# A change to a kernel

A Trainium2 kernel in Tile for eight cores. Each change is traced through the code before it is run; then its result is given, and at the end why.

## The inputs

From the reference program:

~~~python
D_MODEL = 1024
BATCH = 1
SEQ = 256
DEPTH = 1
RWKV_HEADS = 8
RWKV_HEAD_DIM = 64
RWKV_WIDTH = RWKV_HEADS * RWKV_HEAD_DIM
DECAY_LORA = 64
ICLR_LORA = 64
GATE_LORA = 128
ATTN_HEADS = 8
ATTN_HEAD_DIM = 64
ATTN_WIDTH = ATTN_HEADS * ATTN_HEAD_DIM
MOBA_BLOCK = 256
MOBA_TOP_K = 3
Q_CHUNK = 128
POOL_WINDOWS = (2, 4, 8, 16)
POOL_GROUPS = 4
POOL_GROUP_DIM = 128
POOL_WIDTH = POOL_GROUPS * POOL_GROUP_DIM
N_BRANCH = 3
D_FF = 4 * D_MODEL
RMS_EPS = 1e-6
GN_EPS = 64e-5
NEG_INF = -1e30
RWKV_IN = 3 * RWKV_WIDTH + DECAY_LORA + ICLR_LORA + GATE_LORA
ATTN_IN = 3 * ATTN_WIDTH
GATE_IN = N_BRANCH * D_MODEL
N_IN = RWKV_IN + ATTN_IN + POOL_WIDTH + GATE_IN
kernel_name = 'hybrid_rwkv7_moba_pool_gated_block'
_drawn_inputs = setup_float32
def setup_float32(seed: int = 0) -> dict:
    key = jax.random.key(0)
    ks = jax.random.split(key, 24)
    L, D, W = DEPTH, D_MODEL, RWKV_WIDTH
    nrm = lambda k, s: jax.random.normal(k, s, jnp.float32)
    return {
        'x': nrm(ks[0], (BATCH, SEQ, D)),
        'norm1_g': 1.0 + 0.05 * nrm(ks[1], (L, D)),
        'w_in': nrm(ks[2], (L, D, N_IN)) * D ** -0.5,
        'shift_mu': jax.random.uniform(ks[3], (L, RWKV_IN), jnp.float32),
        'w0': jax.random.uniform(ks[4], (L, W), jnp.float32, minval=-6.0, maxval=-1.0),
        'w_up': nrm(ks[5], (L, DECAY_LORA, W)) * 0.5 * DECAY_LORA ** -0.5,
        'a0': 0.5 * nrm(ks[6], (L, W)),
        'a_up': nrm(ks[7], (L, ICLR_LORA, W)) * 0.5 * ICLR_LORA ** -0.5,
        'g_up': nrm(ks[8], (L, GATE_LORA, W)) * GATE_LORA ** -0.5,
        'k_k': 0.85 + 0.05 * nrm(ks[9], (L, W)),
        'k_a': 1.0 + 0.05 * nrm(ks[10], (L, W)),
        'r_k': 0.1 * nrm(ks[11], (L, RWKV_HEADS, RWKV_HEAD_DIM)),
        'lnx_g': 1.0 + 0.05 * nrm(ks[12], (L, W)),
        'lnx_b': 0.01 * nrm(ks[13], (L, W)),
        'qn_g': 1.0 + 0.05 * nrm(ks[14], (L, ATTN_HEAD_DIM)),
        'kn_g': 1.0 + 0.05 * nrm(ks[15], (L, ATTN_HEAD_DIM)),
        'pool_w': nrm(ks[16], (L, POOL_GROUPS, POOL_GROUP_DIM, POOL_GROUP_DIM)) * POOL_GROUP_DIM ** -0.5,
        'pool_scale': 1.0 + 0.1 * nrm(ks[17], (L, POOL_WIDTH)),
        'w_branch': nrm(ks[18], (L, N_BRANCH, W, D)) * W ** -0.5,
        'w_out': nrm(ks[19], (L, D, D)) * D ** -0.5,
        'norm2_g': 1.0 + 0.05 * nrm(ks[20], (L, D)),
        'w_ff1': nrm(ks[21], (L, D, D_FF)) * D ** -0.5,
        'w_ff2': nrm(ks[22], (L, D_FF, D)) * D_FF ** -0.5,
    }
def setup_float32(seed=0):
    import zlib
    import numpy as np
    out = dict(_drawn_inputs(seed))
    spreads = {}
    factors = {'w_up': 8.0,
     'k_k': 17.884,
     'k_a': 3.54,
     'lnx_g': 4.091,
     'lnx_b': 30.041,
     'qn_g': 8.0,
     'kn_g': 8.0}
    for name, (base, spread) in spreads.items():
        noise = np.random.default_rng([zlib.crc32(name.encode()), seed]).standard_normal(out[name].shape)
        drawn = base * np.exp(spread * noise) if base else spread * noise
        out[name] = __import__('jax').numpy.asarray(drawn.astype(out[name].dtype))
    for name, factor in factors.items():
        out[name] = (out[name] * factor).astype(out[name].dtype)
    return out
def setup_inputs():
    return {k: jnp.asarray(v).astype(jnp.bfloat16) for k, v in setup_float32(0).items()}
~~~

## The kernel

This version passes the check below. Parts that the changes do not touch are left out, as marked.

~~~python
import math
import ml_dtypes
import numpy as np
from concourse import bass, mybir
BF = mybir.dt.bfloat16
F32 = mybir.dt.float32
ALU = mybir.AluOpType
ACT = mybir.ActivationFunctionType
AX = mybir.AxisListType
ENG = mybir.EngineType
G8 = [list(range(8))]
MESH = ("core_a", "core_b", "hbm")
T, D = 256, 1024
C_DECAY = math.exp(-0.5)
def input_shard_spec():
    return {
# ... lines 17 to 19 left out
        "w_up": (None, None, MESH), "a_up": (None, None, MESH), "g_up": (None, None, MESH),
# ... lines 21 to 27 left out
def _tables():
# ... lines 29 to 31 left out
    for c in range(8):
        slope = 2.0 ** (-8.0 * (c + 1) / 8)
        w = (2, 4, 8, 16)[c // 2]
        for b, (tb, sb) in enumerate(((0, 0), (1, 0), (1, 1))):
            t, s = tb * 128 + p, sb * 128 + f
            tab[c, :, b * 128:(b + 1) * 128] = np.where(s <= t, -slope * (t - s), -1e30)
        for b, (sb, tb) in enumerate(((0, 0), (0, 1), (1, 1))):
            s, t = sb * 128 + p, tb * 128 + f
            band = ((s <= t) & (s > t - w)) / np.minimum(t + 1, w)
            tab[c, :, 384 + b * 128:384 + (b + 1) * 128] = band - (s == t)
    return tab.astype(ml_dtypes.bfloat16)
def _masks():
    p = np.arange(128)[:, None]
    f = np.arange(128)[None, :]
    bd = (p // 32) == (f // 32)
    su, sl, iu = p < f, p > f, p <= f
    cen = np.zeros((128, 64))
# ... lines 49 to 68 stand in the diff
                assert step() is not None
            continue
        credit += gap
# ... lines 72 to 81 stand in the diff
        with tc.manual_schedule(engines={ENG.PE, ENG.Activation, ENG.DVE, ENG.SP}):
            _body(tc, nc, ins, outs, sb, pp)
def _body(tc, nc, ins, outs, sb, pp):
    out = outs[0]
    V, S, P, TE, SY = nc.vector, nc.scalar, nc.gpsimd, nc.tensor, nc.sync
    tab_d = nc.inline_tensor(_tables(), name="tab")
    msk_d = nc.inline_tensor(_masks(), name="msk")
    mm = TE.matmul
    def st(name, shape, dt=BF):
        return sb.tile(shape, dt, name=name)
# ... lines 92 to 98 stand in the diff
                                           **({"rearrange": pat} if pat.startswith("R p S") else {"repeat": pat}))
            cc.wait_inc(cc.sems[0], 16, acquire=[dst])
    prA = st("prA", [16, 128])
    prB = st("prB", [16, 128])
    prC = st("prC", [16, 128])
    warm = st("warm", [128, 1], F32)
    V.memset(warm[:], 0.0)
    V.memset(prB[:], 0.0)
    V.memset(prC[:], 0.0)
    x = ins["x"][0]
    xa = [st(f"xa{h}", [128, 1024]) for h in range(2)]
    for h in range(2):
        SY.dma_start(out=xa[h][:], in_=x[h * 128:(h + 1) * 128, :])
    msk = st("msk", [128, 832])
    ident = msk[:, 0:128]
    mu = ins["shift_mu"][0]
    S.dma_start(out=ident, in_=msk_d[:, 0:128])
    S.dma_start(out=prA[8:10, :], in_=mu[1536:1792].rearrange("(a b) -> a b", a=2))
    pid = SY.partition_id()
    win = ins["w_in"][0].rearrange("(k p) c -> p k c", p=128)
    SY.dma_start(out=prA[0:8, :], in_=ins["norm1_g"][0].rearrange("(k p) -> k p", k=8))
    w_lora = st("w_lora", [128, 8, 256])
# ... lines 121 to 144 stand in the diff
    SY.dma_start(out=w_p[:], in_=win[:, :, bass.ds((pid // 2) * 128 + 3328, 128)])
    w_g = [st(f"w_g{n}", [128, 8, 128]) for n in range(3)]
    for n in range(3):
        SY.dma_start(out=w_g[n][:], in_=win[:, :, bass.ds(pid * 128 + 3840 + n * 1024, 128)])
    wbr = ins["w_branch"][0]
    wb_ap = st("wb_ap", [128, 8, 128])
    wb_r = st("wb_r", [64, 8, 128])
    SY.dma_start(out=wb_ap[0:64], in_=wbr[1].rearrange("(r p) c -> p r c", p=64))
    SY.dma_start(out=wb_ap[64:128], in_=wbr[2].rearrange("(r p) c -> p r c", p=64))
    SY.dma_start(out=wb_r[:], in_=wbr[0].rearrange("(r p) c -> p r c", p=64))
    xs = st("xs", [128, 2, 128])
    SY.dma_start(out=xs[:], in_=x.rearrange("(h p) d -> p h d", p=128)[:, :, bass.ds(pid * 128, 128)])
    w_o = st("w_o", [128, 8, 128])
    SY.dma_start(out=w_o[:], in_=ins["w_out"][0].rearrange("(r p) c -> p r c", p=128))
    w_f1 = st("w_f1", [128, 8, 512])
    SY.dma_start(out=w_f1[:], in_=ins["w_ff1"][0].rearrange("(r p) c -> p r c", p=128))
    w_f2 = st("w_f2", [128, 4, 1024])
    SY.dma_start(out=w_f2[:], in_=ins["w_ff2"][0].rearrange("(j p) c -> p j c", p=128))
    S.activation(out=warm[:], in_=warm[:], func=ACT.Exp)
    ones = st("ones", [128, 256])
    V.memset(ones[:], 1.0)
    mhalf = st("mhalf", [128, 4], F32)
    V.memset(mhalf[:], -0.5)
    xnT = st("xnT", [128, 8, 256])
    ssq = st("ssq", [128, 4], F32)
    rstd = st("rstd", [128, 2], F32)
    junk = st("junk", [128, 512])
    junk2 = st("junk2", [128, 512])
    xn = [st(f"xn{h}", [128, 1024]) for h in range(2)]
    pfA = st("pfA", [128, 16], F32)
# ... lines 175 to 187 stand in the diff
            prow(prC, row, ins[n][0], P)
        prow(prC, 0, ins["r_k"][0, 0], P)
        prow(prC, 3, ins["pool_scale"][0], P, lo=64)
        prow(prC, 4, ins["norm2_g"][0], P, n=128)
        for i, n in enumerate(("lnx_g", "lnx_b")):
# ... lines 193 to 219 stand in the diff
        for _ in proj_steps(t_, w, lo, n):
            pass
    def shift_mix(m, p_, n, om, muc):
        S.activation(out=m[:], in_=p_[:], func=ACT.Copy, scale=om)
        V.scalar_tensor_tensor(out=m[:, 1:256], in0=p_[:, 0:255], scalar=muc, in1=m[:, 1:256], op0=ALU.mult, op1=ALU.add)
    hB = st("hB", [64, 8], F32)
    dB = st("dB", [64, 8], F32)
    hC = st("hC", [128, 8], F32)
    rkc = st("rkc", [64, 1])
    R = {}
    yap = st("yap", [128, 256])
    yapg = st("yapg", [128, 8, 256])
    gates = [st(f"gate{n}", [128, 256]) for n in range(3)]
    m12 = st("m12", [128, 256])
    id2 = st("id2", [128, 128])
    g1l = st("g1l", [128, 2, 64])
    g2l = st("g2l", [128, 2, 64])
    r_ = st("r_", [64, 256])
    k2 = st("k2", [64, 256])
    v_ = st("v_", [64, 256])
    vc = st("vc", [128, 2, 64])
# ... lines 241 to 252 stand in the diff
        V.tensor_scalar(out=dB[:, 0:2], in0=hB[:, 0:2], scalar1=0.5, scalar2=None, op0=ALU.mult)
        V.tensor_scalar(out=dB[:, 2:5], in0=hB[:, 2:5], scalar1=-1.0, scalar2=1.0, op0=ALU.mult, op1=ALU.add)
# ... lines 255 to 277 stand in the diff
        V.tensor_scalar(out=eb[:, 1:2], in0=cs[:, 127:128], scalar1=-0.5 * C_DECAY, scalar2=None, op0=ALU.mult)
        av = st("av", [64, 256])
        P.tensor_scalar(out=av[:], in0=tha[:], scalar1=0.5, scalar2=0.5, op0=ALU.mult, op1=ALU.add)
# ... lines 281 to 286 stand in the diff
        ep = st("ep", [64, 257])
        V.memset(ep[:, 0:1], 0.0)
        en = st("en", [64, 256])
        S.activation(out=ep[:, 1:257], in_=cs[:], func=ACT.Exp, scale=-0.5 * C_DECAY, bias=eb[:, 0:1])
        S.activation(out=en[:], in_=cs[:], func=ACT.Exp, scale=0.5 * C_DECAY, bias=eb[:, 1:2])
        kr2 = st("kr2", [128, 2], F32)
        V.tensor_scalar(out=kr2[:], in0=kn2[:], scalar1=1e-24, scalar2=None, op0=ALU.max)
        V.reciprocal(out=kr2[:], in_=kr2[:])
        kdg = st("kdg", [128, 2, 128])
        for b in range(2):
# ... lines 297 to 306 stand in the diff
        V.scalar_tensor_tensor(out=ar[:, 0, :], in0=k_[:], scalar=dB[:, 5:6], in1=ep[:, 0:256], op0=ALU.mult,
# ... lines 308 to 315 stand in the diff
        for c in range(2):
            t_ = ps(f"pmn{c}", [128, 2, 128])
            mm(t_[:, 0, :], lhsT=b_t[:, h2[c]], rhs=a_t[:, h2[c]], start=True, stop=True)
            mm(t_[:, 1, :], lhsT=a_t[:, h2[c]], rhs=b_t[:, h2[c]], start=True, stop=True)
            pmn.append(t_)
        for c in range(2):
            MN[c] = st(f"MN0_{c}", [128, 2, 128])
            V.tensor_tensor(out=MN[c][:], in0=pmn[c][:], in1=msk[:, 128:384].rearrange("p (b f) -> p b f", b=2),
                            op=ALU.mult)
            Y[c] = st(f"Y0_{c}", [128, 128])
            V.tensor_tensor(out=Y[c][:], in0=MN[c][:, 0, :], in1=ident, op=ALU.add)
        yield 400
        def square(j, c):
            t_ = ps(f"psq{j}_{c}", [128, 2, 128])
            m, n = MN[c][:, 0, :], MN[c][:, 1, :]
            mm(t_[:, 1, :], lhsT=m, rhs=n, start=True, stop=True)
            nw = st(f"MN{j}_{c}", [128, 2, 128])
            if j < 4:
                mm(t_[:, 0, :], lhsT=n, rhs=m, start=True, stop=True)
                S.activation(out=nw[:], in_=t_[:], func=ACT.Copy)
            else:
                S.activation(out=nw[:, 1, :], in_=t_[:, 1, :], func=ACT.Copy)
            MN[c] = nw
        def grow(j, c):
            t_ = ps(f"pY{j}_{c}", [128, 128])
            mm(t_[:], lhsT=MN[c][:, 1, :], rhs=Y[c][:], start=True, stop=True)
            nw = st(f"Y{j}_{c}", [128, 128])
            V.tensor_tensor(out=nw[:], in0=t_[:], in1=Y[c][:], op=ALU.add)
            Y[c] = nw
        square(1, 0)
        square(1, 1)
        for c in range(2):
            No[c] = st(f"No{c}", [128, 128])
            V.tensor_tensor(out=No[c][:], in0=pmn[c][:, 1, :], in1=msk[:, 384:512], op=ALU.mult)
        V.scalar_tensor_tensor(out=r_[:, 1:256], in0=p_r[:, 0:255], scalar=hB[:, 2:3], in1=r_[:, 1:256], op0=ALU.mult,
# ... lines 351 to 365 stand in the diff
            old = MN[c]
            square(3, c)
# ... lines 368 to 374 stand in the diff
        t_ = ps("pak0", [128, 2, 128])
        mm(t_[:], lhsT=k_t[:, h2[0]], rhs=ar[:, :, h2[0]], start=True, stop=True)
        V.tensor_tensor(out=akq[0][:], in0=t_[:], in1=msk[:, 512:768].rearrange("p (b f) -> p b f", b=2), op=ALU.mult)
        for c in range(2):
            old = MN[c]
            square(4, c)
# ... lines 381 to 387 stand in the diff
        S.activation(out=vc[:], in_=pvc[:], func=ACT.Copy)
        grow(4, 0)
        grow(4, 1)
        wv0 = st("wv0", [128, 64])
        pw0 = ps("pw0", [128, 64])
        mm(pw0[:], lhsT=akq[0][:, 0, :], rhs=vc[:, 0, :], start=True, stop=True)
        S.activation(out=wv0[:], in_=pw0[:], func=ACT.Copy)
# ... lines 395 to 401 stand in the diff
            mm(t_[:, 0, :], lhsT=Y[c][:], rhs=No[c][:], start=True, stop=True)
            mm(t_[:, 1, :], lhsT=No[c][:], rhs=Y[c][:], start=True, stop=True)
            g_ = st(f"GG{c}", [128, 2, 128])
            S.activation(out=g_[:], in_=t_[:], func=ACT.Copy)
            GG.append(g_)
        gmat(0)
        pt0 = ps("pt0", [128, 64])
        mm(pt0[:], lhsT=Y[0][:], rhs=wv0[:], start=True, stop=True)
        tv0 = st("tv0", [128, 64])
# ... lines 411 to 417 stand in the diff
        pt1 = ps("pt1", [128, 64])
        mm(pt1[:], lhsT=GG[0][:, 1, :], rhs=tv0[:], start=True, stop=True)
        S.activation(out=G2T[:], in_=pG2[:], func=ACT.Copy)
        tv1 = st("tv1", [128, 64])
        V.tensor_tensor(out=tv1[:], in0=pt1[:], in1=tv0[:], op=ALU.add)
        V.tensor_tensor(out=GI1[:], in0=GG[1][:, 1, :], in1=ident, op=ALU.add)
        qb = st("qb", [128, 2, 128])
        pqb = ps("pqb", [128, 2, 128])
# ... lines 426 to 432 stand in the diff
        mm(pt2[:], lhsT=G2T[:], rhs=tv1[:], start=True, stop=True)
        u0 = st("u0", [128, 64])
        V.tensor_tensor(out=u0[:], in0=pt2[:], in1=tv1[:], op=ALU.add)
        pS1 = ps("pS1", [128, 128])
        mm(pS1[:], lhsT=GG[1][:, 0, :], rhs=GG[1][:, 1, :], start=True, stop=True)
        S1 = st("S1", [128, 128])
        V.tensor_tensor(out=S1[:], in0=pS1[:], in1=GI1[:], op=ALU.add)
        off = st("off", [128, 4, 128])
        poff = ps("poff", [128, 4, 128])
        mm(poff[:, 0:2, :], lhsT=k_t[:, h2[0]], rhs=ar[:, :, h2[1]], start=True, stop=True)
        mm(poff[:, 2:4, :], lhsT=b_t[:, h2[0]], rhs=ar[:, :, h2[1]], start=True, stop=True)
        S.activation(out=off[:], in_=poff[:], func=ACT.Copy)
# ... lines 445 to 447 left out
        R["yrg"] = [st(f"yrg{h}", [64, 8, 128]) for h in range(2)]
        def norm_a(c):
            osq = st(f"osq{c}", [128, 64])
            S.activation(out=osq[:], in_=po[c][:], func=ACT.Square, scale=0.125, accum_out=ov[:, c:c + 1])
            V.tensor_scalar(out=ov[:, c:c + 1], in0=ov[:, c:c + 1], scalar1=64e-5, scalar2=None, op0=ALU.add)
            P.tensor_tensor(out=ov[:, c:c + 1], in0=ov[:, c:c + 1], in1=mhalf[:, 0:1], op=ALU.pow)
        def norm_b(c):
            y1 = st(f"y1_{c}", [128, 64])
            V.scalar_tensor_tensor(out=y1[:], in0=po[c][:], scalar=ov[:, c:c + 1], in1=g1l[:, c, :], op0=ALU.mult,
                                   op1=ALU.mult)
            pyr = ps(f"pyr{c}", [64, 128])
            mm(pyr[:], lhsT=g2l[:, c, :], rhs=ident, start=True, stop=False)
            mm(pyr[:], lhsT=y1[:], rhs=ident, start=False, stop=True)
# ... lines 461 to 467 stand in the diff
        mm(pw1[:], lhsT=akq[1][:, 0, :], rhs=vc[:, 1, :], start=True, stop=False)
        mm(pw1[:], lhsT=off[:, 0, :], rhs=vc[:, 0, :], start=False, stop=False)
        mm(pw1[:], lhsT=off[:, 2, :], rhs=u0[:], start=False, stop=True)
        Z1 = st("Z1", [128, 128])
        S.activation(out=Z1[:], in_=pZ[:], func=ACT.Copy)
        wv1 = st("wv1", [128, 64])
        V.tensor_copy(out=wv1[:], in_=pw1[:])
        po[1] = ps("po1", [128, 64])
# ... lines 476 to 482 stand in the diff
        V.tensor_copy(out=tv3[:], in_=pt3[:])
        yield "g2l"
        norm_b(0)
        pt4 = ps("pt4", [128, 64])
# ... lines 487 to 501 stand in the diff
        S.activation(out=xg[:], in_=xg[:], func=ACT.Tanh, scale=0.5)
        yield 50
        V.tensor_scalar(out=xg[:], in0=xg[:], scalar1=0.5, scalar2=0.5, op0=ALU.mult, op1=ALU.add)
        ppC = fs("ppC", [128, 5], BF)
        TE.transpose(out=ppC[:], in_=prC[0:5, :], identity=ident[0:5, 0:5])
        V.tensor_copy(out=hC[:, 0:5], in_=ppC[:])
        V.tensor_copy(out=rkc[:], in_=ppC[0:64, 0:1])
        V.tensor_scalar(out=hC[:, 5:6], in0=hC[:, 4:5], scalar1=0.5, scalar2=None, op0=ALU.mult)
        V.tensor_scalar(out=id2[:], in0=ident, scalar1=2.0, scalar2=None, op0=ALU.mult)
        yield 100
        pg = fs("pg", [128, 2, 64])
        for b in range(2):
            mm(pg[:, b, :], lhsT=xg[:, h2[b]], rhs=g_up[:], start=True, stop=True)
        yield 100
# ... lines 516 to 534 stand in the diff
        V.tensor_tensor(out=g2l[:], in0=g2l[:], in1=gt_[:], op=ALU.mult)
        R["g2l"] = True
    def attention():
        ptok = fs("ptok", [128, 2, 192])
# ... lines 539 to 546 stand in the diff
        qj = st("qj", [128, 64])
        for h in range(2):
            for i in range(2):
                S.activation(out=qj[:], in_=ptok[:, h, i * 64:(i + 1) * 64], func=ACT.Square, scale=0.125,
                             accum_out=qss[:, h, i:i + 1])
            yield 50
        qsf = qss[:].rearrange("p a b -> p (a b)")
        V.tensor_scalar(out=qsf, in0=qsf, scalar1=1e-6, scalar2=None, op0=ALU.add)
        P.tensor_tensor(out=qsf, in0=qsf, in1=mhalf[:], op=ALU.pow)
        yield 300
        yield 300
        pqt = fs("pqt", [64, 2, 256], BF)
# ... lines 559 to 563 left out
        for h in range(2):
            for i in range(2):
                TE.transpose(out=pqt[:, i, h2[h]], in_=tok[:, h, i * 64:(i + 1) * 64], identity=ident)
        yield 200
        qk_n = st("qk_n", [64, 2, 256])
        for i in range(2):
            S.activation(out=qk_n[:, i, :], in_=pqt[:, i, :], func=ACT.Copy, scale=hC[0:64, 1 + i:2 + i])
# ... lines 571 to 573 left out
        pl, lg, mx, pe, sm, ptp = ({} for _ in range(6))
        for h in range(2):
            n = 128 * (h + 1)
            pl[h] = fs(f"pl{h}", [128, n])
            mm(pl[h][:], lhsT=qk_n[:, 0, h2[h]], rhs=qk_n[:, 1, 0:n], start=True, stop=True)
# ... lines 579 to 585 left out
        for h in range(2):
# ... lines 587 to 589 left out
            S.activation(out=pe[h][:], in_=lg[h][:], func=ACT.Exp, bias=mx[h][:], accum_out=sm[h][:])
# ... lines 591 to 595 left out
        for h in range(2):
            n = 128 * (h + 1)
            ptp = fs(f"ptp{h}", [128, n], BF)
            for b in range(h + 1):
                TE.transpose(out=ptp[:, b * 128:(b + 1) * 128], in_=pe[h][:, b * 128:(b + 1) * 128], identity=ident)
            yield 100
            S.activation(out=pT[:, h * 128:h * 128 + n], in_=ptp[:], func=ACT.Copy)
            yield 50
        pya = fs("pya", [64, 256])
        mm(pya[:, 0:128], lhsT=va[:, 0, :], rhs=pT[:, 0:128], start=True, stop=True)
        mm(pya[:, 128:256], lhsT=va[:, 0, :], rhs=pT[:, 128:256], start=True, stop=False)
        mm(pya[:, 128:256], lhsT=va[:, 1, :], rhs=pT[:, 256:384], start=False, stop=True)
        yield 200
# ... lines 609 to 614 stand in the diff
                mm(pu[:, h, :], lhsT=xnT[:, k, h2[h]], rhs=w_p[:, k, :], start=(k == 0), stop=(k == 7))
                if k % 4 == 3:
                    yield 220
        us = st("us", [128, 2, 128])
        S.activation(out=us[:], in_=pu[:], func=ACT.Copy)
        yield 100
        pd = fs("pd", [128, 256])
        mm(pd[:, 0:128], lhsT=us[:, 0, :], rhs=tab[:, 384:512], start=True, stop=True)
        mm(pd[:, 128:256], lhsT=us[:, 0, :], rhs=tab[:, 512:640], start=True, stop=False)
        mm(pd[:, 128:256], lhsT=us[:, 1, :], rhs=tab[:, 640:768], start=False, stop=True)
        yield 160
        dT = st("dT", [128, 256])
        V.tensor_copy(out=dT[:], in_=pd[:])
        yield 100
        pyp = fs("pyp", [128, 256])
        mm(pyp[64:128, :], lhsT=pool_w[:], rhs=dT[:], start=True, stop=True)
        yield 100
# ... lines 632 to 646 stand in the diff
        for i, lo in ((0, 0), (1, 64)):
            pb_ = fs(f"pb{i}", [128, 256])
            for r in range(8):
                mm(pb_[:], lhsT=wb_ap[lo:lo + 64, r, :], rhs=yapg[lo:lo + 64, r, :], start=(r == 0), stop=(r == 7))
                if r % 2:
                    yield 214
            m_ = st(f"mb{i}", [128, 256])
# ... lines 654 to 660 stand in the diff
        for r in range(8):
            mm(pbr[:], lhsT=wb_r[:, r, :], rhs=R["yrg"][h][:, r, :], start=(r == 0), stop=(r == 7))
        m0 = st(f"m0_{h}", [128, 128])
        V.scalar_tensor_tensor(out=m0[:], in0=gates[0][:, h2[h]], scalar=1.0, in1=pbr[:], op0=ALU.add, op1=ALU.mult)
        mg = st(f"mg{h}", [128, 128])
        V.tensor_tensor(out=mg[:], in0=m0[:], in1=m12[:, h2[h]], op=ALU.add)
        mgg[h] = st(f"mgg{h}", [128, 8, 128])
        bcast("mg", mgg[h][:], mg[:], 8, f"e2{h}")
        px[h] = ps(f"px{h}", [128, 128])
        mm(px[h][:], lhsT=xs[:, h, :], rhs=id2[:], start=True, stop=False)
    def wout(h):
# ... lines 672 to 674 left out
        V.tensor_scalar(out=x1g[:], in0=px[h][:], scalar1=hC[:, 5:6], scalar2=None, op0=ALU.mult)
        x1gg[h] = st(f"x1gg{h}", [128, 8, 128])
        bcast("x1", x1gg[h][:], x1g[:], 8, f"e3{h}")
    def x1tok(h):
        px2 = fs(f"px2_{h}", [128, 128])
# ... lines 680 to 682 left out
        V.scalar_tensor_tensor(out=x1t[h][:], in0=px2[:], scalar=0.5, in1=xs[:, h, :], op0=ALU.mult, op1=ALU.add)
        jk = st(f"jk{h}", [128, 128])
        sq2[h] = st(f"sq2{h}", [128, 1], F32)
        S.activation(out=jk[:], in_=x1t[h][:], func=ACT.Square, scale=1.0 / 32, accum_out=sq2[h][:])
# ... lines 687 to 690 left out
        V.tensor_reduce(out=s2[h][:], in_=sq2g[:].rearrange("p r o -> p o r"), axis=AX.X, op=ALU.add)
        V.tensor_scalar(out=s2[h][:], in0=s2[h][:], scalar1=1e-6, scalar2=None, op0=ALU.add)
        V.reciprocal(out=s2[h][:], in_=s2[h][:])
    def ffn(h):
        act = []
        pf2 = [ps(f"pf2_{h}_{q}", [128, 4, 128]) for q in range(2)]
# ... lines 697 to 699 left out
        for j in range(4):
            pz = fs(f"pz{h}_{j}", [128, 128])
            for r in range(8):
                mm(pz[:], lhsT=w_f1[:, r, j * 128:(j + 1) * 128], rhs=x1gg[h][:, r, :], start=(r == 0), stop=(r == 7))
            rl = st(f"rl{h}_{j}", [128, 128])
            S.activation(out=rl[:], in_=pz[:], func=ACT.Relu)
            aj = st(f"aj{h}_{j}", [128, 128])
# ... lines 707 to 713 left out
        V.tensor_copy(out=fp[:, 4:8, :], in_=pf2[1][:])
        S.activation(out=fp[:, 0:4, :], in_=pf2[0][:], func=ACT.Copy)
        fg[h] = st(f"fg{h}", [128, 8, 128])
        bcast("ff", fg[h][:], fp[:], 8, f"e5{h}", "R p S f -> S p R f")
    def final(h):
        pfin = ps(f"pfin{h}", [128, 128])
        for r in range(8):
            mm(pfin[:], lhsT=ident, rhs=fg[h][:, r, :], start=(r == 0), stop=(r == 7))
        of = st(f"of{h}", [128, 128])
        V.scalar_tensor_tensor(out=of[:], in0=pfin[:], scalar=s2[h][:], in1=x1t[h][:], op0=ALU.mult, op1=ALU.add)
        ofg = st(f"ofg{h}", [128, 8, 128])
# ... lines 725 to 738 stand in the diff
~~~

## The check

Each version is built for the chip and then run in the instruction-level simulator with its race detector on. The run must end, and the outputs must be finite and agree with the reference within bounds. A version can fail by a data race, a semaphore race, a deadlock, NaN or inf, wrong values, a read of memory that it has not written, or a refusal by the build. The simulator fills memory that was never written with NaN and refuses most reads of bytes that still belong to an earlier tile. Tile gives a tile its slot at its first write; tiles of one tag take their slots in the order in which the code first writes them, while other ready work may be reordered; a deadlock over slots is found when the kernel is built.

## Change 1, to the kernel above

~~~diff
--- before.py
+++ after.py
@@ -49,20 +49,26 @@
     cen[:64] = np.eye(64) - 1.0 / 64
     parts = [np.eye(128), 1.0 * (su & bd), 1.0 * (sl & bd), 1.0 * (sl & ~bd), 1.0 * su, 1.0 * iu, cen]
     return np.concatenate(parts, axis=1).astype(ml_dtypes.bfloat16)
-def _interleave(main, fillers, done):
+def _interleave(main, fillers, done, idle):
     fillers = list(fillers)
-    credit, turn = 0, 0
+    turn = 0
     def step():
         nonlocal turn
-        while fillers:
+        tried = 0
+        while fillers and tried < len(fillers):
             turn %= len(fillers)
             try:
                 cost = next(fillers[turn])
-                turn += 1
-                return cost
             except StopIteration:
                 fillers.pop(turn)
+                tried = 0
+                continue
+            turn += 1
+            if cost is not None:
+                return cost
+            tried += 1
         return None
+    credit = 0
     for gap in main:
         if isinstance(gap, str):
             while gap not in done:
@@ -72,10 +78,13 @@
         while credit > 0:
             cost = step()
             if cost is None:
+                idle(credit)
+                credit = 0
                 break
             credit -= cost
     while step() is not None:
         pass
+    assert not fillers
 def kernel(tc, ins, outs):
     nc = tc.nc
     with tc.sbuf_pool(name="sb", bufs=1) as sb, tc.psum_pool(name="ps", bufs=8) as pp:
@@ -92,7 +101,16 @@
     def ps(name, shape, dt=F32):
         return pp.tile(shape, dt, name=name, tag="m", bufs=5)
     def fs(name, shape, dt=F32):
-        return pp.tile(shape, dt, name=name, tag="f", bufs=3)
+        return pp.tile(shape, dt, name=name, tag="f", bufs=2)
+    zz = st("zz", [128, 256])
+    V.memset(zz[:], 0.0)
+    wps = pp.tile([128, 256], F32, name="wps", tag="w", bufs=1)
+    def idle(ns):
+        n = int(ns * 2.4) // 128
+        while n > 0:
+            w = 256 if n > 1 else 128
+            mm(wps[:, 0:w], lhsT=zz[:, 0:128], rhs=zz[:, 0:w], start=True, stop=True)
+            n -= w // 128
     def bcast(name, dst, src, n, stream, pat="R p f -> S p R f"):
         with tc.collective(replica_groups=G8, shared_outs=[dst], sems=1, stream=stream) as cc:
             cc.remote_dma_broadcast_einops(dst, src, remote_sem=cc.sems[0],
@@ -121,24 +139,24 @@
     SY.dma_start(out=w_lora[:], in_=win[:, :, 1536:1792])
     def prow(t_, row, ap, eng=SY, lo=0, n=64):
         eng.dma_start(out=t_[row:row + 1, lo:lo + n], in_=ap.unsqueeze(0))
+    w_r, w_k, w_v = (st(f"w_{n}", [128, 8, 64]) for n in "rkv")
+    SY.dma_start(out=w_k[:], in_=win[:, :, bass.ds(pid * 64 + 512, 64)])
     prow(prB, 0, ins["w0"][0])
     prow(prB, 1, ins["a0"][0])
     w_up = st("w_up", [128, 64])
     SY.dma_start(out=w_up[0:64, :], in_=ins["w_up"][0])
     SY.dma_start(out=w_up[64:128, :], in_=ins["a_up"][0])
     SY.dma_start(out=prB[2:5, 0:64], in_=mu[0:1536].rearrange("(i c) -> i c", i=3)[:, bass.ds(pid * 64, 64)])
-    w_r, w_k, w_v = (st(f"w_{n}", [128, 8, 64]) for n in "rkv")
-    SY.dma_start(out=w_k[:], in_=win[:, :, bass.ds(pid * 64 + 512, 64)])
     prow(prB, 5, ins["k_k"][0])
     prow(prB, 6, ins["k_a"][0])
     SY.dma_start(out=w_r[:], in_=win[:, :, bass.ds(pid * 64, 64)])
     SY.dma_start(out=w_v[:], in_=win[:, :, bass.ds(pid * 64 + 1024, 64)])
+    w_at = st("w_at", [128, 8, 192])
+    for i, o in enumerate((1792, 2304, 2816)):
+        SY.dma_start(out=w_at[:, :, i * 64:(i + 1) * 64], in_=win[:, :, bass.ds(pid * 64 + o, 64)])
     SY.dma_start(out=msk[:, 128:832], in_=msk_d[:, 128:832])
     g_up = st("g_up", [128, 64])
     SY.dma_start(out=g_up[:], in_=ins["g_up"][0])
-    w_at = st("w_at", [128, 8, 192])
-    for i, o in enumerate((1792, 2304, 2816)):
-        SY.dma_start(out=w_at[:, :, i * 64:(i + 1) * 64], in_=win[:, :, bass.ds(pid * 64 + o, 64)])
     tab = st("tab", [128, 768])
     SY.dma_start(out=tab[:], in_=tab_d[bass.ds(pid, 1)].rearrange("o p f -> (o p) f"))
     w_p = st("w_p", [128, 8, 128])
@@ -175,13 +193,38 @@
     omA = st("omA", [128, 2], F32)
     g1b = st("g1b", [128, 8])
     pows = []
-    for h in range(2):
+    idle(20 * 107)
+    def sumsq(h):
         S.activation(out=junk[:], in_=xa[h][:, 0:512], func=ACT.Square, scale=1.0 / 32, accum_out=ssq[:, 2 * h:2 * h + 1])
         V.scalar_tensor_tensor(out=junk2[:], in0=xa[h][:, 512:1024], scalar=1.0 / D, in1=xa[h][:, 512:1024],
                                op0=ALU.mult, op1=ALU.mult, accum_out=ssq[:, 2 * h + 1:2 * h + 2])
+    def rs(h):
         V.scalar_tensor_tensor(out=rstd[:, h:h + 1], in0=ssq[:, 2 * h:2 * h + 1], scalar=1e-6,
                                in1=ssq[:, 2 * h + 1:2 * h + 2], op0=ALU.add, op1=ALU.add)
         pows.append(P.tensor_tensor(out=rstd[:, h:h + 1], in0=rstd[:, h:h + 1], in1=mhalf[:, 0:1], op=ALU.pow))
+    def scale_x(h):
+        for q in range(2):
+            V.tensor_scalar(out=xn[h][:, q * 512:(q + 1) * 512], in0=xa[h][:, q * 512:(q + 1) * 512],
+                            scalar1=rstd[:, h:h + 1], scalar2=None, op0=ALU.mult)
+    def flip_x(h):
+        hs = slice(h * 128, (h + 1) * 128)
+        tp = [ps(f"tp{h}_{q}", [128, 4, 128], BF) for q in range(2)]
+        for k in range(8):
+            TE.transpose(out=tp[k // 4][:, k % 4, :], in_=xn[h][:, k * 128:(k + 1) * 128], identity=ident)
+        for k in (5, 6, 7):
+            S.activation(out=xnT[:, k, hs], in_=tp[1][:, k - 4, :], func=ACT.Copy, scale=pfA[:, k:k + 1])
+        V.tensor_tensor(out=xnT[:, 0:4, hs], in0=tp[0][:], in1=g1b[:, 0:4].unsqueeze(2).to_broadcast([128, 4, 128]),
+                        op=ALU.mult)
+        V.tensor_scalar(out=xnT[:, 4, hs], in0=tp[1][:, 0, :], scalar1=pfA[:, 4:5], scalar2=None, op0=ALU.mult)
+    sumsq(0)
+    rs(0)
+    sumsq(1)
+    ppA = ps("ppA", [128, 10], BF)
+    TE.transpose(out=ppA[:], in_=prA[0:10, :], identity=ident[0:10, 0:10])
+    S.activation(out=pfA[:, 0:10], in_=ppA[:], func=ACT.Copy)
+    V.tensor_copy(out=g1b[:], in_=ppA[:, 0:8])
+    scale_x(0)
+    rs(1)
     with tc.issue_after(pows[1].ins):
         lnx = st("lnx", [128, 2, 64])
         for row, n in ((1, "qn_g"), (2, "kn_g")):
@@ -193,27 +236,13 @@
             P.dma_start(out=lnx[:, i, :], in_=ins[n][:, :].to_broadcast([128, 64]))
         pool_w = st("pool_w", [128, 64])
         P.dma_start(out=pool_w[:], in_=ins["pool_w"][0, 0])
-    ppA = ps("ppA", [128, 10], BF)
-    TE.transpose(out=ppA[:], in_=prA[0:10, :], identity=ident[0:10, 0:10])
-    S.activation(out=pfA[:, 0:10], in_=ppA[:], func=ACT.Copy)
-    V.tensor_copy(out=g1b[:], in_=ppA[:, 0:8])
-    for h in range(2):
-        tp = ps(f"tp{h}", [128, 8, 128], BF)
-        for q in range(2):
-            V.tensor_scalar(out=xn[h][:, q * 512:(q + 1) * 512], in0=xa[h][:, q * 512:(q + 1) * 512],
-                            scalar1=rstd[:, h:h + 1], scalar2=None, op0=ALU.mult)
-            for k in range(4 * q, 4 * q + 4):
-                TE.transpose(out=tp[:, k, :], in_=xn[h][:, k * 128:(k + 1) * 128], identity=ident)
-        hs = slice(h * 128, (h + 1) * 128)
-        V.tensor_tensor(out=xnT[:, 0:4, hs], in0=tp[:, 0:4, :], in1=g1b[:, 0:4].unsqueeze(2).to_broadcast([128, 4, 128]),
-                        op=ALU.mult)
-        for k in (4, 5, 6):
-            S.activation(out=xnT[:, k, hs], in_=tp[:, k, :], func=ACT.Copy, scale=pfA[:, k:k + 1])
-        V.tensor_scalar(out=xnT[:, 7, hs], in0=tp[:, 7, :], scalar1=pfA[:, 7:8], scalar2=None, op0=ALU.mult)
+    flip_x(0)
+    scale_x(1)
+    flip_x(1)
     V.tensor_scalar(out=omA[:], in0=pfA[:, 8:10], scalar1=-1.0, scalar2=1.0, op0=ALU.mult, op1=ALU.add)
     def proj_steps(t_, w, lo, n, step=8):
         for k in range(8):
-            mm(t_[:], lhsT=w[:, k, lo:lo + n], rhs=xnT[:, k, :], start=(k == 0), stop=(k == 7))
+            mm(t_, lhsT=w[:, k, lo:lo + n], rhs=xnT[:, k, :], start=(k == 0), stop=(k == 7))
             if k % step == step - 1:
                 yield 107 * step
     def proj(t_, w, lo, n):
@@ -241,12 +270,12 @@
     h2 = (slice(0, 128), slice(128, 256))
     def rwkv():
         p_wa = ps("p_wa", [128, 256])
-        proj(p_wa, w_lora, 0, 128)
-        ppB = fs("ppB", [128, 7], BF)
+        proj(p_wa[:], w_lora, 0, 128)
+        ppB = ps("ppB", [128, 7], BF)
         xwa = st("xwa", [128, 256])
         shift_mix(xwa, p_wa, 128, omA[:, 0:1], pfA[:, 8:9])
         p_k = ps("p_k", [64, 256])
-        proj(p_k, w_k, 0, 64)
+        proj(p_k[:], w_k, 0, 64)
         TE.transpose(out=ppB[:], in_=prB[0:7, :], identity=ident[0:7, 0:7])
         S.activation(out=xwa[0:64, :], in_=xwa[0:64, :], func=ACT.Tanh)
         V.tensor_copy(out=hB[:, 0:7], in_=ppB[0:64, :])
@@ -255,23 +284,24 @@
         V.tensor_scalar(out=dB[:, 5:6], in0=hB[:, 5:6], scalar1=-1.0, scalar2=None, op0=ALU.mult)
         V.tensor_scalar(out=dB[:, 6:7], in0=hB[:, 6:7], scalar1=0.5, scalar2=None, op0=ALU.mult)
         V.tensor_scalar(out=dB[:, 7:8], in0=hB[:, 6:7], scalar1=-0.5, scalar2=1.0, op0=ALU.mult, op1=ALU.add)
-        za = ps("za", [64, 256])
-        mm(za[:], lhsT=w_up[64:128, :], rhs=xwa[64:128, :], start=True, stop=True)
-        zw = ps("zw", [64, 256])
-        mm(zw[:], lhsT=w_up[0:64, :], rhs=xwa[0:64, :], start=True, stop=True)
+        za_, zw_ = ps("za", [64, 256]), ps("zw", [64, 256])
+        zw, za = zw_[:], za_[:]
+        mm(za, lhsT=w_up[64:128, :], rhs=xwa[64:128, :], start=True, stop=True)
+        mm(zw, lhsT=w_up[0:64, :], rhs=xwa[0:64, :], start=True, stop=True)
         k_ = st("k_", [64, 256])
         S.activation(out=k_[:], in_=p_k[:], func=ACT.Copy, scale=dB[:, 3:4])
         V.scalar_tensor_tensor(out=k_[:, 1:256], in0=p_k[:, 0:255], scalar=hB[:, 3:4], in1=k_[:, 1:256],
                                op0=ALU.mult, op1=ALU.add)
         thw = st("thw", [64, 256], F32)
-        S.activation(out=thw[:], in_=zw[:], func=ACT.Tanh, scale=0.5, bias=dB[:, 0:1])
+        S.activation(out=thw[:], in_=zw, func=ACT.Tanh, scale=0.5, bias=dB[:, 0:1])
         tha = st("tha", [64, 256])
-        S.activation(out=tha[:], in_=za[:], func=ACT.Tanh, scale=0.5, bias=dB[:, 1:2])
+        S.activation(out=tha[:], in_=za, func=ACT.Tanh, scale=0.5, bias=dB[:, 1:2])
         ksq = st("ksq", [64, 256])
         S.activation(out=ksq[:], in_=k_[:], func=ACT.Square, scale=hB[:, 5:6])
         cs = st("cs", [64, 256], F32)
         V.tensor_tensor_scan(out=cs[:], data0=thw[:], data1=ones[0:64, :], initial=0.0, op0=ALU.add, op1=ALU.add)
-        p_r = ps("p_r", [64, 256])
+        prv = ps("prv", [64, 2, 256])
+        p_r, p_v = prv[:, 0, :], prv[:, 1, :]
         proj(p_r, w_r, 0, 64)
         eb = st("eb", [64, 2], F32)
         V.tensor_scalar(out=eb[:, 0:1], in0=cs[:, 127:128], scalar1=0.5 * C_DECAY, scalar2=None, op0=ALU.mult)
@@ -281,6 +311,7 @@
         kf = st("kf", [64, 256])
         P.tensor_scalar(out=kf[:], in0=tha[:], scalar1=dB[:, 6:7], scalar2=dB[:, 7:8], op0=ALU.mult, op1=ALU.add)
         P.tensor_tensor(out=k2[:], in0=k_[:], in1=kf[:], op=ALU.mult)
+        yield 300
         kn2 = ps("kn2", [128, 2])
         for b in range(2):
             mm(kn2[:, b:b + 1], lhsT=ksq[:, h2[b]], rhs=ones[0:64, 0:1], start=True, stop=True)
@@ -297,10 +328,10 @@
             V.tensor_scalar(out=kdg[:, b, :], in0=ident, scalar1=kr2[:, b:b + 1], scalar2=None, op0=ALU.mult)
         ka = st("ka", [64, 256])
         V.scalar_tensor_tensor(out=ka[:], in0=k_[:], scalar=hB[:, 5:6], in1=av[:], op0=ALU.mult, op1=ALU.mult)
+        yield 400
         pkr = ps("pkr", [64, 256])
         for b in range(2):
             mm(pkr[:, h2[b]], lhsT=ones[:, 0:64], rhs=kdg[:, b, :], start=True, stop=True)
-        p_v = ps("p_v", [64, 256])
         proj(p_v, w_v, 0, 64)
         ar = st("ar", [64, 2, 256])
         bk = st("bk", [64, 2, 256])
@@ -308,8 +339,8 @@
                                op1=ALU.mult)
         V.tensor_tensor(out=ka[:], in0=pkr[:], in1=ka[:], op=ALU.mult)
         V.tensor_tensor(out=bk[:, 0, :], in0=ka[:], in1=en[:], op=ALU.mult)
-        S.activation(out=r_[:], in_=p_r[:], func=ACT.Copy, scale=dB[:, 2:3])
-        yield 400
+        S.activation(out=r_[:], in_=p_r, func=ACT.Copy, scale=dB[:, 2:3])
+        yield 900
         a_t, r_t, b_t, k_t = ar[:, 0, :], ar[:, 1, :], bk[:, 0, :], bk[:, 1, :]
         MN, No, Y = [None, None], [None, None], [None, None]
         pmn = []
@@ -351,15 +382,15 @@
                                op1=ALU.add)
         V.tensor_tensor(out=k_t, in0=k2[:], in1=en[:], op=ALU.mult)
         V.tensor_tensor(out=r_t, in0=r_[:], in1=ep[:, 1:257], op=ALU.mult)
-        yield 300
+        yield 400
         for c in range(2):
             grow_old = MN[c]
             square(2, c)
             new, MN[c] = MN[c], grow_old
             grow(1, c)
             MN[c] = new
-            yield 200
-        S.activation(out=v_[:], in_=p_v[:], func=ACT.Copy, scale=dB[:, 4:5])
+            yield 400
+        S.activation(out=v_[:], in_=p_v, func=ACT.Copy, scale=dB[:, 4:5])
         V.scalar_tensor_tensor(out=v_[:, 1:256], in0=p_v[:, 0:255], scalar=hB[:, 4:5], in1=v_[:, 1:256], op0=ALU.mult,
                                op1=ALU.add)
         for c in range(2):
@@ -368,7 +399,7 @@
             new, MN[c] = MN[c], old
             grow(2, c)
             MN[c] = new
-            yield 200
+            yield 400
         R["kr"] = True
         akq = [st(f"akq{c}", [128, 2, 128]) for c in range(2)]
         pak = []
@@ -381,7 +412,7 @@
             new, MN[c] = MN[c], old
             grow(3, c)
             MN[c] = new
-            yield 150
+            yield 400
         pvc = ps("pvc", [128, 2, 64])
         for b in range(2):
             mm(pvc[:, b, :], lhsT=v_[:, h2[b]], rhs=msk[0:64, 768:832], start=True, stop=True)
@@ -395,7 +426,7 @@
         t_ = ps("pak1", [128, 2, 128])
         mm(t_[:], lhsT=k_t[:, h2[1]], rhs=ar[:, :, h2[1]], start=True, stop=True)
         V.tensor_tensor(out=akq[1][:], in0=t_[:], in1=msk[:, 512:768].rearrange("p (b f) -> p b f", b=2), op=ALU.mult)
-        yield 200
+        yield 400
         GG = []
         def gmat(c):
             t_ = ps(f"pG{c}", [128, 2, 128])
@@ -411,7 +442,7 @@
         V.tensor_copy(out=tv0[:], in_=pt0[:])
         gmat(1)
         GI1 = st("GI1", [128, 128])
-        yield 250
+        yield 400
         pG2 = ps("pG2_0", [128, 128])
         mm(pG2[:], lhsT=GG[0][:, 0, :], rhs=GG[0][:, 1, :], start=True, stop=True)
         G2T = st("G2T", [128, 128])
@@ -426,7 +457,7 @@
         for c in range(2):
             mm(pqb[:, c, :], lhsT=b_t[:, h2[c]], rhs=r_t[:, h2[c]], start=True, stop=True)
         V.tensor_tensor(out=qb[:], in0=pqb[:], in1=msk[:, 640:768].unsqueeze(1).to_broadcast([128, 2, 128]), op=ALU.mult)
-        yield 100
+        yield 400
         po = [ps("po0", [128, 64]), None]
         mm(po[0][:], lhsT=akq[0][:, 1, :], rhs=vc[:, 0, :], start=True, stop=False)
         pt2 = ps("pt2", [128, 64])
@@ -461,7 +492,7 @@
             V.tensor_copy(out=yr[c][:], in_=pyr[:])
             bcast("yr", R["yrg"][c][:], yr[c][:], 8, f"e1{c}")
         norm_a(0)
-        yield 100
+        yield 400
         pZ = ps("pZ", [128, 128])
         mm(pZ[:], lhsT=GG[1][:, 0, :], rhs=S1[:], start=True, stop=True)
         pw1 = ps("pw1", [128, 64])
@@ -476,7 +507,7 @@
         mm(po[1][:], lhsT=off[:, 1, :], rhs=vc[:, 0, :], start=True, stop=False)
         mm(po[1][:], lhsT=akq[1][:, 1, :], rhs=vc[:, 1, :], start=False, stop=False)
         mm(po[1][:], lhsT=off[:, 3, :], rhs=u0[:], start=False, stop=False)
-        yield 100
+        yield 400
         pt3 = ps("pt3", [128, 64])
         mm(pt3[:], lhsT=Y[1][:], rhs=wv1[:], start=True, stop=True)
         tv3 = st("tv3", [128, 64])
@@ -487,15 +518,15 @@
         mm(pt4[:], lhsT=Z1[:], rhs=tv3[:], start=True, stop=True)
         u1 = st("u1", [128, 64])
         V.tensor_tensor(out=u1[:], in0=pt4[:], in1=tv3[:], op=ALU.add)
-        yield 200
+        yield 400
         mm(po[1][:], lhsT=qb[:, 1, :], rhs=u1[:], start=False, stop=True)
         norm_a(1)
         yield 600
         norm_b(1)
-        yield 300
+        yield 400
     def gate_bonus():
         p_xg = fs("p_xg", [128, 256])
-        yield from proj_steps(p_xg, w_lora, 128, 128, 2)
+        yield from proj_steps(p_xg[:], w_lora, 128, 128, 2)
         xg = st("xg", [128, 256])
         shift_mix(xg, p_xg, 128, omA[:, 1:2], pfA[:, 9:10])
         yield 50
@@ -516,19 +547,24 @@
         gt_ = st("gt_", [128, 2, 64])
         S.activation(out=gt_[:], in_=pg[:], func=ACT.Copy)
         P.tensor_tensor(out=g1l[:], in0=gt_[:], in1=lnx[:, 0, :].unsqueeze(1).to_broadcast([128, 2, 64]), op=ALU.mult)
+        R["gt"] = gt_
+    def bonus():
+        gt_ = R["gt"]
         while "kr" not in R:
-            yield 100
+            yield None
         rk = st("rk", [64, 256])
         P.tensor_tensor(out=rk[:], in0=r_[:], in1=k2[:], op=ALU.mult)
         yield 100
         pbo = fs("pbo", [128, 2])
+        for b in range(2):
+            mm(pbo[:, b:b + 1], lhsT=rk[:, h2[b]], rhs=rkc[:], start=True, stop=True)
+        bo = st("bo", [128, 2], F32)
+        V.tensor_copy(out=bo[:], in_=pbo[:])
+        yield 50
         pvt = fs("pvt", [128, 2, 64], BF)
         for b in range(2):
             TE.transpose(out=pvt[:, b, :], in_=v_[:, h2[b]], identity=ident[0:64, 0:64])
-            mm(pbo[:, b:b + 1], lhsT=rk[:, h2[b]], rhs=rkc[:], start=True, stop=True)
-        yield 150
-        bo = st("bo", [128, 2], F32)
-        V.tensor_copy(out=bo[:], in_=pbo[:])
+        yield 100
         for b in range(2):
             V.scalar_tensor_tensor(out=g2l[:, b, :], in0=pvt[:, b, :], scalar=bo[:, b:b + 1], in1=lnx[:, 1, :],
                                    op0=ALU.mult, op1=ALU.add)
@@ -539,8 +575,8 @@
         for h in range(2):
             for k in range(8):
                 mm(ptok[:, h, :], lhsT=xnT[:, k, h2[h]], rhs=w_at[:, k, :], start=(k == 0), stop=(k == 7))
-                if k % 2:
-                    yield 170
+                if k % 4 == 3:
+                    yield 340
         tok = st("tok", [128, 2, 192])
         V.tensor_copy(out=tok[:], in_=ptok[:])
         qss = st("qss", [128, 2, 2], F32)
@@ -609,6 +645,7 @@
         S.activation(out=yap[0:64, :], in_=pya[:], func=ACT.Copy)
         R["attn"] = True
     def pool_gates():
+        yield from gate_bonus()
         pu = fs("pu", [128, 2, 128])
         for h in range(2):
             for k in range(8):
@@ -632,15 +669,13 @@
         V.tensor_scalar(out=yap[64:128, :], in0=pyp[64:128, :], scalar1=hC[64:128, 3:4], scalar2=None, op0=ALU.mult)
         for n in (1, 2, 0):
             pgt = fs(f"pgt{n}", [128, 256])
-            yield from proj_steps(pgt, w_g[n], 0, 128, 2)
+            yield from proj_steps(pgt[:], w_g[n], 0, 128, 2)
             S.activation(out=gates[n][:], in_=pgt[:], func=ACT.Tanh, scale=0.5)
+            if n == 1:
+                yield from bonus()
         while "attn" not in R:
-            yield 100
+            yield None
         bcast("yap", yapg[:], yap[:], 8, "e0")
-        R["e0"] = True
-    def branches():
-        while "e0" not in R:
-            yield 100
         for _ in range(8):
             yield 200
         ms = []
@@ -654,7 +689,7 @@
             V.scalar_tensor_tensor(out=m_[:], in0=gates[1 + i][:], scalar=1.0, in1=pb_[:], op0=ALU.add, op1=ALU.mult)
             ms.append(m_)
         V.tensor_tensor(out=m12[:], in0=ms[0][:], in1=ms[1][:], op=ALU.add)
-    _interleave(rwkv(), [gate_bonus(), attention(), pool_gates(), branches()], R)
+    _interleave(rwkv(), [attention(), pool_gates()], R, idle)
     px, mgg, x1gg, x1t, s2, fg, sq2 = {}, {}, {}, {}, {}, {}, {}
     def branch(h):
         pbr = ps(f"pbr{h}", [128, 128])
@@ -725,14 +760,18 @@
         bcast("of", ofg[:], of[:], 8, f"e6{h}")
         SY.dma_start(out=out[0, h * 128:(h + 1) * 128, :], in_=ofg[:].rearrange("p r d -> p (r d)"))
     branch(0)
+    idle(800)
     branch(1)
+    idle(800)
     wout(0)
     x1tok(0)
     wout(1)
     x1tok(1)
     norm2(0)
+    idle(500)
     ffn(0)
     norm2(1)
     ffn(1)
+    idle(300)
     final(0)
     final(1)
~~~

### Trace

1. The diff in order, without judgement.
- `_interleave` gains `idle`; a filler may yield `None`, and the end gains `assert not fillers`.
- Tag `f` goes from 3 to 2 slots. `zz` [128,256], `wps` (tag `w`, 1 slot) and `idle` are new.
- Weight DMAs are reordered on SP.
- The norm prologue is split into `sumsq`, `rs`, `scale_x` and `flip_x`; `tp` becomes two [128,4,128] tiles per half. The `issue_after` block now precedes `ppA`'s old place.
- `proj_steps` takes an AP; `ppB` moves to tag `m`; `p_r` and `p_v` share `prv` [64,2,256].
- Yield costs change, and two yields move into the early part of `rwkv`.
- `bonus` is split off; four fillers become two.
- `idle` calls are added in the tail.

2. PSUM space. `m` has 5, `f` has 2 and `w` has 1, so 8 banks, the number the Trainium skill gives per partition. `prv` takes 2*256*4 = 2048 bytes per partition, exactly one bank. Each `tp` takes 4*128*2 = 1024 bytes and is padded to a bank. `zz` adds 512 bytes of SBUF. No space fault here.

3. `idle`. `V.memset(zz[:], 0.0)` covers all 256 columns before any use. `idle(20 * 107)`: 2140*2.4 = 5136, //128 = 40, so 20 matmuls of width 256. With n = 1 the width is 128 and `w // 128` = 1, so the loop ends. Every matmul is `start=True` on `wps`, all from PE, and nobody reads `wps`. Both operands are bf16 in SBUF. Legal.

4. Prologue: who writes what before it is read? `sumsq(0)` writes `ssq` columns 0 and 1, `rs(0)` reads them and gives `rstd` column 0; `scale_x(0)` reads that. `rs(1)` follows `sumsq(1)` and precedes `scale_x(1)`. `pows[1]` exists when `tc.issue_after(pows[1].ins)` runs. `pfA` and `g1b` are written before `flip_x(0)`. In `flip_x`, k = 0..3 go through DVE, 4 through DVE, and 5, 6, 7 through ACT with `tp[1]` indices 1, 2, 3: all eight planes of `xnT` for both halves. ACT and DVE both read `tp[1]`; Tile orders two engines on one bank of a tensor. The DVE order is scale 0, flip 0, scale 1, flip 1; flip 0 needs only transposes of `xn[0]`, so no cycle.

5. `m` slots by hand. `ppA`, `tp0_0`, `tp0_1`, `tp1_0`, `tp1_1` make five. `p_wa` is the sixth and takes `ppA`'s slot, whose readers were traced earlier. `p_k` and `ppB` need the `tp0` tiles, also read earlier. At `zw` the live tiles are `p_wa`, `p_k`, `ppB`, `za`, `zw`: five at most. `prv` can use `p_wa`'s slot, read in `shift_mix`. Later `prv`, `pmn0`, `pmn1`, `psq1_0`, `psq1_1` make five, with `kn2` and `pkr` already read by earlier instructions. After that `prv` replaces what were two tiles. This closes.

6. Does `p_v`'s first matmul spoil `p_r` in the shared bank? The Trainium skill's PSUM page says `first_mm` clears bits over the bank and written quadrants, not data. `p_r`'s group has ended at k = 7 before `proj(p_v, w_v, 0, 64)` starts, and no later matmul adds to `p_r`. The reads of `p_r` by ACT (`r_`) and DVE are traced after `p_v`'s matmuls and are ordered by Tile. Values survive.

7. AP passing. `mm(t_, ...)` needs APs: the callers give `p_wa[:]`, `p_k[:]`, `p_r`, `p_v`, `p_xg[:]`, `pgt[:]`. `zw` and `za` are APs. `p_r[:, 0:255]` slices an AP, as `ident[0:7, 0:7]` does. No caller is missed in the printed lines.

8. Is `hC` written before `attention` reads it? `attention` goes first, then strict alternation. Before `qk_n` attention yields 4 (`ptok`), 2 (squares), 2 (the 300s) and 1 (200), so the read falls in its 10th turn or later. `gate_bonus` yields 4 in `p_xg` and twice 50, so `hC` is written in the pool filler's 7th turn. Pool turn 9 precedes attention turn 10. Written in time.

9. `step` with `None`. While `kr` is missing and attention still runs, `tried` becomes 1 and attention's cost returns. With attention popped, `tried` reaches 1 = `len(fillers)` and `None` returns, so `idle(credit)` runs and credit is cleared. At `yield "g2l"`, `R["kr"] = True` is long set, so `bonus` no longer yields `None` and every `step` advances until `R["g2l"]`. Waiting on `attn` comes after that point, and attention never yields `None` in printed lines. At the end both run out and `assert not fillers` holds.

10. `f` slots with two fillers. The pool filler holds one tile at a time: `p_xg` is read before `ppC`, `ppC` before `pg`, `pg` into `gt_` before `pu`, then `pd`, `pyp`, `pgt`. In `bonus`, `pbo` is copied into `bo` before `pvt` is written, and `pgt1` is read before `bonus` begins. Attention: `ptok` is read by `tok` and the squares before `pqt`; `pqt` is read by `qk_n`; each `ptp` is copied before the next. Could `pl0` and `pl1` both stay live across a yield while `pu` is held? That would want three of two slots. The lines that read `pl` are left out, so no fault is shown. In the tail `px2` and `pz` are one-at-a-time in the printed lines.

11. `bonus` data: `v_`, `r_`, `k2` are written before `kr`. `pbo`'s two single-column matmuls are separate closed groups; the second start keeps the first column's data. `g1l` is traced before `norm_b(0)`, `g2l` too. `prC` rows are loaded by DMAs traced before `ppC`, and `w_k`'s DMA comes after `pid`.

12. Merging `branches` keeps `yapg` behind `bcast("yap", ...)` and its wait. `m12`, `gates` and `id2` are complete when `_interleave` returns, before `branch(0)`. The tail `idle` calls touch only `zz` and `wps`.

13. Weighing: the printed lines show no fault. The riskiest new access is the `f` rotation over two slots, closed for the printed tiles by `V.tensor_copy(out=bo[:], in_=pbo[:])` before `pvt`; the unseen readers of `pl` leave some chance of a slot deadlock. The forecast is a pass.

Verdict before the run: it passes the check (chance of passing: 79 in 100).

### Result

The version passed the check.

## Why change 1 passed

A near version deadlocked:

~~~text
concourse.bass_interp.DeadlockException: Deadlock detected!
Tile pu_363 (needed by I-364, InstMatmult from kernel.py::646) is waiting for a slot of tag 'f' of pool 'ps' (bufs=2); all of that tag's slots are held by p_xg_339, ptok_342.
If the tiles on a line above must be live at the same time, raise bufs= for their tag or give some of them another tag.
Core 0, ins I-365, InstMatmult from kernel.py::646 deadlocked waiting for instruction I-364, InstMatmult from kernel.py::646 to start in instruction I-365
Core 0, ins I-366, InstMatmult from kernel.py::646 deadlocked waiting for instruction I-365, InstMatmult from kernel.py::646 to start in instruction I-366
[cut]
~~~

From that version to this one (the hunks that bear on the fault; 10 others are left out):

~~~diff
--- before.py
+++ after.py
@@ -641,4 +646,5 @@
         R["attn"] = True
     def pool_gates():
+        yield from gate_bonus()
         pu = fs("pu", [128, 2, 128])
         for h in range(2):
@@ -664,13 +670,11 @@
         for n in (1, 2, 0):
             pgt = fs(f"pgt{n}", [128, 256])
-            yield from proj_steps(pgt, w_g[n], 0, 128, 2)
+            yield from proj_steps(pgt[:], w_g[n], 0, 128, 2)
             S.activation(out=gates[n][:], in_=pgt[:], func=ACT.Tanh, scale=0.5)
+            if n == 1:
+                yield from bonus()
         while "attn" not in R:
             yield None
         bcast("yap", yapg[:], yap[:], 8, "e0")
-        R["e0"] = True
-    def branches():
-        while "e0" not in R:
-            yield None
         for _ in range(8):
             yield 200
@@ -686,5 +690,5 @@
             ms.append(m_)
         V.tensor_tensor(out=m12[:], in0=ms[0][:], in1=ms[1][:], op=ALU.add)
-    _interleave(rwkv(), [gate_bonus(), attention(), pool_gates(), branches()], R, idle)
+    _interleave(rwkv(), [attention(), pool_gates()], R, idle)
     px, mgg, x1gg, x1t, s2, fg, sq2 = {}, {}, {}, {}, {}, {}, {}
     def branch(h):
~~~

The tightest place is tag `f`, cut to `bufs=2`. A filler that keeps an `f` tile open across a yield occupies a slot until the tile's last reader. With two fillers, `[attention(), pool_gates()]`, and about one open tile each, two slots suffice.

`yield from gate_bonus()` at the head of `pool_gates` keeps this true: `p_xg` is read by `shift_mix` before the first `pu` matmul is written. In the near version `gate_bonus()` was a filler of its own beside `attention()` and `pool_gates()`. The message shows the outcome: `pu_363` waits for a slot of tag `f` while `p_xg_339` and `ptok_342` hold both. Likely the matmuls that would finish those two tiles stand behind `pu`'s on the in-order PE queue, so neither slot could come free.

`bonus` follows the same discipline: `V.tensor_copy(out=bo[:], in_=pbo[:])` now precedes `pvt`'s first write, where the kernel before the change wrote both tiles in one loop. It starts only after `pgt1` has been read. `branches` was folded in as well, so its `pb` tiles no longer come from a separate filler. The deciding rule, that a tag's slots bound its live tiles, comes from the message.

On a chip. No chip run of this version is shown, and a pass in the simulator leaves that open.

The trace in hindsight. The forecast was right. Step 10 decided it: one open tile in the pool filler, with `p_xg` read before `pu`. Step 1 misreads two things: the `yield 300` and `yield 400` early in `rwkv` are added, not moved, and it is `ppA` that moved ahead of the `issue_after` block, which stood before `ppA`'s old place already. Step 5 stands: five tiles precede `p_wa`, and `p_k` and then `ppB` follow it in rotation. Step 8's count stands: the printed 4+2+2+1 yields put the `hC` read in turn 10 or later, and the pool filler's 4+2 yields put the write in turn 7. Step 10 left the readers of `pl` open, as they are left out; the pass settles that no slot deadlock arises there. Steps 9 and 10 rested partly on left-out attention lines.

To carry over. When a tag loses slots in a kernel that interleaves generators, count the tiles each generator can hold open across a yield and compare the sum with `bufs`; chaining two generators with `yield from` removes one holder.
